# Reworked load order and early prefetch: weight tile 1, the input sum of squares, and the y reload for the output projection

A Trainium2 kernel in raw Bass, reviewed for correctness before it was run.

## The reference

~~~python
import jax, jax.numpy as jnp
from jax import lax
import numpy as np
D_MODEL = 2048
BATCH = 1
SEQ = 1024
DEPTH = 1
CHUNK = 64
EPS = 1e-6
NEG_INF = -1e30
A_HEADS = 6
A_DK = 128
A_DV = 128
A_QF = A_HEADS * A_DK
A_WIDTH = A_HEADS * A_DV
B_HEADS = 5
B_DH = 128
B_WIDTH = B_HEADS * B_DH
B_PREV_CHUNKS = 8
B_BAND = B_PREV_CHUNKS + 1
REL_CLIP = 128
C_HEADS = 5
C_DK = 64
C_DV = 128
C_QK = C_HEADS * C_DK
C_WIDTH = C_HEADS * C_DV
ROPE_BASE = 10000.0
D_MIX = A_WIDTH + B_WIDTH + C_WIDTH
SPLIT_SIZES = (A_QF, A_QF, A_WIDTH, A_WIDTH,
               B_WIDTH, B_WIDTH, B_WIDTH, B_WIDTH,
               C_QK, C_QK, C_WIDTH, C_WIDTH)
D_IN = 2 * A_QF + 2 * A_WIDTH + 4 * B_WIDTH + 2 * C_QK + 2 * C_WIDTH
kernel_name = "hybrid_hgrn2_bandattn_retention"
def rmsnorm(x, gain):
    x32 = x.astype(jnp.float32)
    y = x32 * lax.rsqrt(jnp.mean(x32 * x32, axis=-1, keepdims=True) + EPS)
    return (y * gain.astype(jnp.float32)).astype(x.dtype)
def split_columns(t):
    parts, start = [], 0
    for size in SPLIT_SIZES:
        parts.append(t[..., start:start + size])
        start += size
    return parts
def hgrn2_group(q, f_logit, i, lb, gain):
    f32 = jnp.float32
    bsz, s, _ = q.shape
    n = s // CHUNK
    lb = lb.astype(f32)
    z = f_logit.astype(f32)
    log_f = jnp.logaddexp(jnp.log(lb), jnp.log1p(-lb) + jax.nn.log_sigmoid(z))
    k = (1.0 - lb) * jax.nn.sigmoid(-z)
    q = jax.nn.silu(q.astype(f32)) * (A_DK ** -0.5)
    def to_chunks(t, d):
        return t.reshape(bsz, n, CHUNK, A_HEADS, d).transpose(1, 0, 3, 2, 4)
    qc, kc, gc = to_chunks(q, A_DK), to_chunks(k, A_DK), to_chunks(log_f, A_DK)
    vc = to_chunks(i.astype(f32), A_DV)
    causal = jnp.tril(jnp.ones((CHUNK, CHUNK), dtype=bool))
    def step(state, inp):
        qn, kn, vn, gn = inp
        b = jnp.cumsum(gn, axis=2)
        b_last = b[:, :, -1:, :]
        o_inter = jnp.einsum('bhtk,bhkv->bhtv', qn * jnp.exp(b), state)
        diff = b[:, :, :, None, :] - b[:, :, None, :, :]
        decay = jnp.exp(jnp.where(causal[:, :, None], diff, -jnp.inf))
        scores = jnp.einsum('bhtsk,bhsk->bhts', qn[:, :, :, None, :] * decay, kn)
        o = o_inter + jnp.einsum('bhts,bhsv->bhtv', scores, vn)
        new_state = (jnp.exp(b_last[:, :, 0, :])[..., None] * state
                     + jnp.einsum('bhsk,bhsv->bhkv', kn * jnp.exp(b_last - b), vn))
        return new_state, o
    s0 = jnp.zeros((bsz, A_HEADS, A_DK, A_DV), f32)
    _, o = lax.scan(step, s0, (qc, kc, vc, gc))
    o = o * lax.rsqrt(jnp.mean(o * o, axis=-1, keepdims=True) + EPS) * gain.astype(f32)
    return o.transpose(1, 0, 3, 2, 4).reshape(bsz, s, A_WIDTH)
def band_attention_group(q, k, v, rel_bias):
    f32 = jnp.float32
    bsz, s, _ = q.shape
    n = s // CHUNK
    def to_chunks(t):
        return t.reshape(bsz, n, CHUNK, B_HEADS, B_DH).transpose(0, 3, 1, 2, 4)
    qc, kc, vc = to_chunks(q), to_chunks(k), to_chunks(v)
    pad = ((0, 0), (0, 0), (B_PREV_CHUNKS, 0), (0, 0), (0, 0))
    band_idx = jnp.arange(n)[:, None] + jnp.arange(B_BAND)[None, :]
    k_band = jnp.pad(kc, pad)[:, :, band_idx].reshape(bsz, B_HEADS, n, B_BAND * CHUNK, B_DH)
    v_band = jnp.pad(vc, pad)[:, :, band_idx].reshape(bsz, B_HEADS, n, B_BAND * CHUNK, B_DH)
    q_pos = jnp.arange(CHUNK)
    k_pos = jnp.arange(B_BAND * CHUNK) - B_PREV_CHUNKS * CHUNK
    rel = q_pos[:, None] - k_pos[None, :]
    bias = rel_bias[:, jnp.clip(rel, -REL_CLIP, REL_CLIP) + REL_CLIP].astype(f32)
    valid = (jnp.arange(n)[:, None] + jnp.arange(B_BAND * CHUNK)[None, :] // CHUNK) >= B_PREV_CHUNKS
    scores = jnp.einsum('bhnqd,bhnkd->bhnqk', qc, k_band, preferred_element_type=f32)
    scores = scores * (B_DH ** -0.5) + bias[None, :, None]
    scores = jnp.where(valid[None, None, :, None, :], scores, NEG_INF)
    p = jax.nn.softmax(scores, axis=-1)
    o = jnp.einsum('bhnqk,bhnkd->bhnqd', p.astype(v_band.dtype), v_band, preferred_element_type=f32)
    return o.transpose(0, 2, 3, 1, 4).reshape(bsz, s, B_WIDTH)
def apply_rotary(t, cos, sin):
    t1, t2 = t[..., :C_DK // 2], t[..., C_DK // 2:]
    c, s = cos[None, :, None, :], sin[None, :, None, :]
    return jnp.concatenate([t1 * c - t2 * s, t1 * s + t2 * c], axis=-1)
def retention_group(q, k, v, cos, sin):
    f32 = jnp.float32
    bsz, s, _ = q.shape
    n = s // CHUNK
    q = apply_rotary(q.astype(f32).reshape(bsz, s, C_HEADS, C_DK), cos, sin)
    k = apply_rotary(k.astype(f32).reshape(bsz, s, C_HEADS, C_DK), cos, sin) * (C_DK ** -0.5)
    def to_chunks(t, d):
        return t.reshape(bsz, n, CHUNK, C_HEADS, d).transpose(0, 3, 1, 2, 4)
    qc, kc = to_chunks(q, C_DK), to_chunks(k, C_DK)
    vc = to_chunks(v.astype(f32).reshape(bsz, s, C_HEADS, C_DV), C_DV)
    log_gamma = jnp.log1p(-jnp.exp2(-5.0 - jnp.arange(C_HEADS, dtype=f32)))
    pos = jnp.arange(CHUNK, dtype=f32)
    rel = pos[:, None] - pos[None, :]
    decay_mask = jnp.where(rel >= 0, jnp.exp(log_gamma[:, None, None] * jnp.maximum(rel, 0.0)), 0.0)
    scores = jnp.einsum('bhnik,bhnjk->bhnij', qc, kc) * decay_mask[None, :, None]
    o_intra = jnp.einsum('bhnij,bhnjv->bhniv', scores, vc)
    k_dec = kc * jnp.exp(log_gamma[:, None] * (CHUNK - 1 - pos)[None, :])[None, :, None, :, None]
    d_state = jnp.einsum('bhnjk,bhnjv->bhnkv', k_dec, vc)
    chunk_decay = jnp.exp(log_gamma * CHUNK)[None, :, None, None]
    def step(state, ds):
        return chunk_decay * state + ds, state
    s0 = jnp.zeros((bsz, C_HEADS, C_DK, C_DV), f32)
    _, prev_state = lax.scan(step, s0, d_state.transpose(2, 0, 1, 3, 4))
    prev_state = prev_state.transpose(1, 2, 0, 3, 4)
    q_dec = qc * jnp.exp(log_gamma[:, None] * (pos + 1.0)[None, :])[None, :, None, :, None]
    o = o_intra + jnp.einsum('bhnik,bhnkv->bhniv', q_dec, prev_state)
    o = o * lax.rsqrt(jnp.mean(o * o, axis=-1, keepdims=True) + EPS)
    return o.transpose(0, 2, 3, 1, 4).reshape(bsz, s, C_WIDTH)
def hybrid_layer(x, w_in, norm_gain, lb, hgrn_gain, rel_bias, w_out, cos, sin):
    h = rmsnorm(x, norm_gain)
    proj = jnp.einsum('bsd,de->bse', h, w_in)
    aq, af, ai, ag, bq, bk, bv, bg, cq, ck, cv, cg = split_columns(proj)
    ya = hgrn2_group(aq, af, ai, lb, hgrn_gain).astype(x.dtype) * jax.nn.silu(ag)
    yb = band_attention_group(bq, bk, bv, rel_bias).astype(x.dtype) * jax.nn.silu(bg)
    yc = retention_group(cq, ck, cv, cos, sin).astype(x.dtype) * jax.nn.silu(cg)
    y = jnp.concatenate([ya, yb, yc], axis=-1)
    return x + jnp.einsum('bse,ed->bsd', y, w_out)
def setup_inputs(seed: int = 0) -> dict:
    key = jax.random.key(seed)
    ks = jax.random.split(key, 8)
    x = jax.random.normal(ks[0], (BATCH, SEQ, D_MODEL), jnp.float32)
    w_in = jax.random.normal(ks[1], (DEPTH, D_MODEL, D_IN), jnp.float32) * D_MODEL ** -0.5
    norm_gain = 1.0 + 0.05 * jax.random.normal(ks[2], (DEPTH, D_MODEL), jnp.float32)
    lb_logits = 0.5 * jax.random.normal(ks[3], (DEPTH, A_QF), jnp.float32)
    hgrn_norm_gain = 1.0 + 0.05 * jax.random.normal(ks[4], (DEPTH, A_DV), jnp.float32)
    rel_bias = 0.1 * jax.random.normal(ks[5], (DEPTH, B_HEADS, 2 * REL_CLIP + 1), jnp.float32)
    w_out = jax.random.normal(ks[6], (DEPTH, D_MIX, D_MODEL), jnp.float32) * D_MIX ** -0.5
    final_gain = 1.0 + 0.05 * jax.random.normal(ks[7], (D_MODEL,), jnp.float32)
    return {"x": x, "w_in": w_in, "norm_gain": norm_gain, "lb_logits": lb_logits,
            "hgrn_norm_gain": hgrn_norm_gain, "rel_bias": rel_bias, "w_out": w_out,
            "final_gain": final_gain}
def reference(x, w_in, norm_gain, lb_logits, hgrn_norm_gain, rel_bias, w_out, final_gain):
    s = x.shape[1]
    lb_all = jnp.cumsum(jax.nn.softmax(lb_logits.astype(jnp.float32), axis=0), axis=0)
    lb_all = lb_all - lb_all[0:1]
    inv_freq = ROPE_BASE ** (-jnp.linspace(0.0, 1.0, C_DK // 2, dtype=jnp.float32))
    ang = jnp.arange(s, dtype=jnp.float32)[:, None] * inv_freq[None, :]
    cos, sin = jnp.cos(ang), jnp.sin(ang)
    for layer in range(DEPTH):
        x = hybrid_layer(x, w_in[layer], norm_gain[layer], lb_all[layer], hgrn_norm_gain[layer],
                         rel_bias[layer], w_out[layer], cos, sin)
    return rmsnorm(x, final_gain)
_drawn_inputs = setup_inputs
def setup_inputs(seed=0):
    import zlib
    import numpy as np
    out = dict(_drawn_inputs(seed))
    spreads = {}
    factors = {'hgrn_norm_gain': 3.414, 'rel_bias': 29.628}
    for name, (base, spread) in spreads.items():
        noise = np.random.default_rng([zlib.crc32(name.encode()), seed]).standard_normal(out[name].shape)
        drawn = base * np.exp(spread * noise) if base else spread * noise
        out[name] = __import__('jax').numpy.asarray(drawn.astype(out[name].dtype))
    for name, factor in factors.items():
        out[name] = (out[name] * factor).astype(out[name].dtype)
    return out
~~~

## The kernel before

This version passed the check below.

Parts that the change does not touch are left out, as marked.

~~~python
from contextlib import ExitStack
import numpy as np
import concourse.bass as bass
from concourse import mybir
F32 = mybir.dt.float32
F32R = mybir.dt.float32r
I8 = mybir.dt.int8
ALU = mybir.AluOpType
ACT = mybir.ActivationFunctionType
AX_X = mybir.AxisListType.X
P = 128
D_MODEL, SEQ = 2048, 1024
KB = D_MODEL // P
GRAN = 4
NG = KB // GRAN
BLK = SEQ // P
HALF = 512
EPS = 1e-6
NEG_INF = -1e30
SAFE = 40.0
A_HEADS, A_DK = 6, 128
B_HEADS, B_DH, B_BAND = 5, 128, 5
C_HEADS, C_DK = 5, 64
REL = 2 * 128 + 1
BAND = B_BAND * P
A0, B0, C0 = 0, A_HEADS, A_HEADS + B_HEADS
UNITS = A_HEADS + B_HEADS + C_HEADS
TA, TB = 0, 4 * A_HEADS
TC = TB + 4 * B_HEADS
TO = TC + 3 * C_HEADS
TILES = TO + D_MODEL // P
LEVELS = [64, 32, 16, 8, 4, 2, 1]
NL = len(LEVELS)
WIDE = 2
# ... lines 35 to 40 left out
def shape_tables():
# ... lines 42 to 57 left out
    cos = np.tile(np.cos(ang).astype(np.float32).T, (4, 1))
    sin = np.tile(np.sin(ang).astype(np.float32).T, (4, 1))
# ... lines 60 to 69 left out
def build(nc, xT, w, gain, lbl, hgain, relb, fgain, ident_d, level_d, start_d, swap_d, rot_d, dec_d, outT):
    y_dram = nc.dram_tensor("y_scratch", (UNITS, P, SEQ), F32, kind="Internal").ap()
    rel_dram = nc.dram_tensor("rel_scratch", (B_HEADS, BAND + P), F32, kind="Internal").ap()
    with ExitStack() as ctx:
        def sb(name, shape, dt=F32):
            return ctx.enter_context(nc.sbuf_tensor(name, shape, dt))
        def sem(name):
            return ctx.enter_context(nc.semaphore(name))
# ... lines 78 to 108 left out
        CQK, CK, CQD, CSC, CST, CKT, CCOS, CSIN, CDEC = range(7, 16)
        LV = [LV0, LV1]
        bias = arena[:, BIAS, 0:BAND]
        BP, BT = [BP0, BP1], [BT0, BT1]
# ... lines 113 to 115 left out
        prj = [ctx.enter_context(nc.psum_tensor(f"prj{n}", [P, SEQ], F32)) for n in range(2)]
        mix = [ctx.enter_context(nc.psum_tensor(f"mix{n}", [P, SEQ], F32)) for n in range(2)]
# ... lines 118 to 171 left out
        y_ready = sem("y_ready")
        y_stored = sem("y_stored")
        bias_in = sem("bias_in")
        bias_ready = sem("bias_ready")
        p_max = sem("p_max")
        p_exp = sem("p_exp")
        p_inv = sem("p_inv")
        p_ready = sem("p_ready")
        ctab_in = sem("ctab_in")
        cdec_in = sem("cdec_in")
        c_zeroed = sem("c_zeroed")
        c_cos = sem("c_cos")
        c_rot = sem("c_rot")
        c_k = sem("c_k")
        c_qd = sem("c_qd")
        yl_in = [sem(f"yl_in{n}") for n in range(4)]
        yl_hi = sem("yl_hi")
        yl_lo = sem("yl_lo")
        xr_in = [sem(f"xr_in{n}") for n in range(2)]
        fin_log = sem("fin_log")
        fin_rstd = sem("fin_rstd")
        out_ready = sem("out_ready")
        out_stored = sem("out_stored")
        block = ctx.enter_context(nc.Block())
        XS = [T1, T2, T3, GATE]
        SQ = [VT, V]
        YS = [12, 13, 14, 15]
        @block.sync
        def _(sp):
            def load_x(d):
                if d >= 4:
                    sp.wait_ge(h_lo, d - 3)
                    sp.wait_ge(sq_ready, d - 3)
                sp.dma_start(arr(XS[d % 4]), xT[d]).then_inc(x_in[d % 4], 16)
            def load_w(g, first=False):
                for q in range(NG):
                    if not first:
                        sp.wait_ge(w_split, g * NG + (q + 1 - NG))
                    sp.dma_start(w_raw[q][:], w[g, :, q]).then_inc(w_in[q], 16)
            sp.dma_start(gain_sb[:], gain).then_inc(gain_in, 16)
            load_x(0)
            load_x(1)
            load_w(0, first=True)
            for d in range(2, 4):
                load_x(d)
            sp.dma_start(ident[:], ident_d).then_inc(const_in, 16)
            sp.dma_start(level_f32, level_d).then_inc(const_in, 16)
            sp.dma_start(start_f32, start_d).then_inc(const_in, 16)
            sp.dma_start(fgain_sb[:], fgain).then_inc(const_in, 16)
            sp.dma_start(hgain_sb[:], hgain).then_inc(const_in, 16)
            sp.dma_start(lb_all[:, 3, :], lbl).then_inc(const_in, 16)
            sp.dma_start(relrow, relb).then_inc(const_in, 16)
            for d in range(4, KB):
                load_x(d)
            with sp.Fori(1, TILES) as g:
                load_w(g)
            for half in range(2):
                cols = slice(half * HALF, half * HALF + HALF)
                for c in range(KB):
                    sp.wait_ge(out_ready, half * KB + c + 1)
                    sp.dma_start(outT[c][:, cols], arr(c)[:, cols]).then_inc(out_stored, 16)
            sp.wait_ge(out_stored, 2 * 16 * KB)
            sp.wait_ge(y_stored, 16 * UNITS)
        @block.gpsimd
        def _(pool):
            nc.gpsimd.memset(ones[:], 1.0).then_inc(ones_ready, 1)
            nc.gpsimd.memset(eps_sb[:], EPS).then_inc(ones_ready, 1)
            pool.wait_ge(ones_ready, 1)
            def split(g, first=False):
                for q in range(NG):
                    pool.wait_ge(w_in[q], 16 * g + 16)
                    if not first:
                        pool.wait_ge(w_used, g * NG + (q + 1 - NG))
# ... lines 245 to 250 left out
            split(0, first=True)
            with pool.Fori(1, TILES) as g:
                split(g)
        @block.tensor
        def _(pe):
            def nothing():
                pass
            def project(g, pair, free, stages, before=None):
                if free is not None:
                    pe.wait_ge(tile_evicted, free)
                for q in range(NG):
                    pe.wait_ge(w_split, g * NG + q + 1)
                    for kk in range(GRAN):
                        k = q * GRAN + kk
                        if before:
                            before(k)
                        for wt, mv in ((w_hi, mv_hi), (w_hi, mv_lo), (w_lo, mv_hi)):
                            for half in range(2):
                                cols = slice(half * HALF, half * HALF + HALF)
                                last = nc.tensor.matmul(
                                    prj[pair][:, cols], wt[q][:, kk, :], mv[:, k, cols],
                                    start=(k == 0 and wt is w_hi and mv is mv_hi),
                                    stop=(k == KB - 1 and wt is w_lo))
                    last.then_inc(w_used, 1)
                    stages[q]()
            def project_pair(g, pairs, ready, after_granule=nothing):
                for q in range(NG):
                    for kk in range(GRAN):
                        k = q * GRAN + kk
                        ready(k)
                        for t in range(2):
                            s = 2 * q + t
                            if kk == 0:
                                pe.wait_ge(w_split, g * NG + s + 1)
                            for wt, mv in ((w_hi, mv_hi), (w_hi, mv_lo), (w_lo, mv_hi)):
                                for half in range(2):
                                    cols = slice(half * HALF, half * HALF + HALF)
                                    last = nc.tensor.matmul(
                                        prj[pairs[t]][:, cols], wt[s % NG][:, kk, :], mv[:, k, cols],
                                        start=(k == 0 and wt is w_hi and mv is mv_hi),
                                        stop=(k == KB - 1 and wt is w_lo))
                            if kk == GRAN - 1:
                                last.then_inc(w_used, 1)
                    if q == 0:
                        after_granule()
            def project_last(g, pair, free, between):
                pe.wait_ge(tile_evicted, free)
                for half in range(2):
                    cols = slice(half * HALF, half * HALF + HALF)
                    for k in range(KB):
                        q, kk = k // GRAN, k % GRAN
                        if kk == 0 and half == 0:
                            pe.wait_ge(w_split, g * NG + q + 1)
                        if half == 1 and k == 6:
                            between()
                        for wt, mv in ((w_hi, mv_hi), (w_hi, mv_lo), (w_lo, mv_hi)):
                            last = nc.tensor.matmul(
                                prj[pair][:, cols], wt[q][:, kk, :], mv[:, k, cols],
                                start=(k == 0 and wt is w_hi and mv is mv_hi),
                                stop=(k == KB - 1 and wt is w_lo))
                    last.then_inc(half_done, 1)
            def fill(n, before):
                pe.wait_ge(drained[n], before)
            def transposes(n, src, wait, value, before):
                pe.wait_ge(const_in, 112)
# ... lines 316 to 356 left out
            def a_state(u):
                def stage():
                    pe.wait_ge(drained[1], A_M1 * u + 5)
                    pe.wait_ge(drained[0], A_M0 * u + 5)
                    for c in range(BLK - 1):
                        last = nc.tensor.matmul(mixb(1)[:, c, :], blocks(KDT)[:, c, :],
# ... lines 363 to 365 left out
            def a_out(u):
                def stage():
                    pe.wait_ge(drained[1], A_M1 * u + 6)
                    pe.wait_ge(qe_ready, u + 1)
                    fill(0, A_M0 * u + 5)
# ... lines 371 to 401 left out
            def b_ptr(i, p):
                pe.wait_ge(p_ready, BLK * i + p + 1)
                fill(1, M1_B + B_M1 * i + 2 * p)
                nk = min(p + 1, B_BAND)
# ... lines 406 to 427 left out
            def c_swap(i):
                def stage():
                    pe.wait_ge(tile_evicted, TC + 3 * i + 1)
                    if isinstance(i, int) and i == 0:
                        pe.wait_ge(ctab_in, 48)
                    fill(0, M0_C + C_M0 * i)
                    for half in range(2):
# ... lines 435 to 453 left out
            def c_state(i):
                def stage():
                    pe.wait_ge(drained[1], M1_C + C_M1 * i + 1)
                    fill(0, M0_C + C_M0 * i + 2)
                    kt = arena[:, CKT, 0:BLK * C_DK].rearrange("p (c k) -> p c k", c=BLK)
# ... lines 459 to 463 left out
            def c_out(i):
                def stage():
                    pe.wait_ge(drained[0], M0_C + C_M0 * i + 3)
                    pe.wait_ge(c_qd, i + 1)
                    fill(1, M1_C + C_M1 * i + 2)
# ... lines 469 to 472 left out
                            last = nc.tensor.matmul(mixb(1)[:, c, :], blocks(CST)[:, c, :],
                                                    blocks(CQD)[:, c, :], start=False, stop=True)
                    last.then_inc(filled[1], 1)
                return stage
            def c_ss(i):
                return sum_squares(0, A_HEADS + i + 1, M0_C + C_M0 * i + 3)
            def a_late(u):
                return [a_level(u, 5), a_level(u, 6), a_kdtr(u), a_state(u),
                        nothing, a_out(u), a_ss(u), nothing]
            def b_late(i):
                return [b_visit(i, 4), b_visit(i, 5), b_visit(i, 6), b_visit(i, 7),
                        b_visit(i, 8), b_visit(i, 9), nothing, nothing]
            def c_late(i):
                return [c_out(i), c_ss(i), nothing, nothing, nothing, nothing, nothing, nothing]
            none8 = [nothing] * 8
            def ones_product(cols):
                return nc.tensor.matmul(mix[0][:, cols], ones[:], rstd[:, cols], start=True, stop=True)
            def start_tiles():
                project_pair(0, (0, 1), lambda k: pe.wait_ge(h_lo, k + 1))
                pe.wait_ge(ones_ready, 1)
                pe.wait_ge(sq_added, KB)
                for half in range(2):
                    last = ones_product(slice(half * HALF, half * HALF + HALF))
                last.then_inc(ss_ready, 1)
                pe.wait_ge(rms_log, 1)
            def a_unit(u, late, start=False):
                g = 4 * u
                if start:
                    start_tiles()
                else:
                    project(g, 0, g - 1, late[0:4])
                    project(g + 1, 1, g, late[4:8])
                project(g + 2, 0, g + 1, [nothing, nothing, a_diag(u), a_level(u, 0)])
                project(g + 3, 1, g + 2, [a_level(u, 1), a_level(u, 2), a_level(u, 3), a_level(u, 4)])
            def b_unit(i, late):
                g = TB + 4 * i
                project(g, 0, g - 1, late[0:4])
                project(g + 1, 1, g, late[4:8])
                project(g + 2, 0, g + 1, none8[0:4])
                project(g + 3, 1, g + 2, [b_vtr_visit(i), b_visit(i, 1), b_visit(i, 2), b_visit(i, 3)])
            def b_vtr_visit(i):
                def stage():
                    b_vtr(i)()
                    b_visit(i, 0)()
                return stage
            def c_unit(i, late):
                g = TC + 3 * i
                project(g, 0, g, late[0:4])
                project(g + 1, 1, g, [nothing, c_swap(i), nothing, nothing])
                project(g + 2, 0, g + 1, [c_vtr_k(i), c_scores(i), c_state(i), nothing])
            def c_vtr_k(i):
                def stage():
# ... lines 525 to 527 left out
            a_unit(0, none8, start=True)
            with pe.Fori(1, A_HEADS) as u:
                a_unit(u, a_late(u - 1))
            b_unit(0, a_late(A_HEADS - 1))
# ... lines 532 to 541 left out
            pe.wait_ge(tile_evicted, TO)
            project_pair(TO, (1, 0), lambda k: pe.wait_ge(yl_lo, k + 1), c_ss(C_HEADS - 1))
            with pe.Fori(1, KB // 2 - 1) as j:
                project(TO + 2 * j, 1, TO + 2 * j - 1, none8[0:4])
                project(TO + 2 * j + 1, 0, TO + 2 * j, none8[0:4])
            project(TILES - 2, 1, TILES - 3, none8[0:4])
            def output_ss(half):
                pe.wait_ge(sq_added, 2 * KB + half)
                ones_product(slice(half * HALF, half * HALF + HALF)).then_inc(ss_ready, 1)
            def first_output_ss():
                fill(0, M0_O)
# ... lines 553 to 556 left out
        def _(act):
            def nothing():
                pass
            def exp(out, src, **kw):
# ... lines 561 to 563 left out
            def inv_rms(src, dst, count, log_done):
                act.wait_ge(ones_ready, 2)
                ln(dst, src, scale=1.0 / count, bias=eps_sb[:, 0:1]).then_inc(*log_done[0:2])
                act.wait_ge(log_done[0], log_done[2])
# ... lines 568 to 575 left out
            def copy_v(fills):
                act.wait_ge(filled[0], fills)
                nc.scalar.activation(arr(V), mix[0][:], ACT.Copy).then_inc(drained[0], 1)
            def store_y(u):
                act.wait_ge(y_ready, u + 1)
                act.dma_start(y_dram[u], arr(Y)).then_inc(y_stored, 16)
            nc.scalar.preload_act_table_set("natural_log_exp_and_others")
            act.wait_ge(gain_in, 16)
            for d in range(KB):
# ... lines 585 to 587 left out
                if d >= 2:
                    act.wait_ge(sq_added, d - 1)
                nc.scalar.activation(arr(SQ[d % 2]), arr(XS[d % 4]), ACT.Square).then_inc(sq_ready, 1)
            act.wait_ge(start_dve, 1)
            exp(lb_all[:, 0, :], lb_all[:, 0, :]).then_inc(lb_exp, 1)
            act.wait_ge(rel_wide, 2)
            act.dma_start(rel_dram, arena[0:B_HEADS, Y, 0:BAND + P]).then_inc(y_stored, 16)
            act.wait_ge(ss_ready, 1)
            inv_rms(mix[0][:], rstd[:], D_MODEL, (rms_log, 1, 1)).then_inc(rstd_ready, 1)
            def a_unit(u):
                act.wait_ge(z_clamped, u + 1)
                exp(arr(T2), arr(T2), scale=-1.0).then_inc(z_exp, 1)
                act.wait_ge(z_exp, u + 1)
                ln(arr(T3), arr(T2), bias=1.0).then_inc(z_log, 1)
                act.wait_ge(lb_copied, u + 1)
                ln(arr(B), arr(T2), scale=lb_now[:, 0, :], bias=1.0).then_inc(z_loglb, 1)
                act.wait_ge(z_log, u + 1)
                exp(arr(K), arr(T3), scale=-1.0).then_inc(z_sig, 1)
                sigmoid(2 * u)
                act.wait_ge(b_ready, 2 * u + 2)
                exp(arr(QE), arr(B)).then_inc(qe_exp, 1)
                exp(end_dec[:, :], blocks(B)[:, :, P - 1]).then_inc(end_ready, 1)
                act.wait_ge(kd_diff, u + 1)
                exp(arr(T3), arr(T3)).then_inc(kd_exp, 1)
                for n in range(NL):
                    if n == NL - 1:
# ... lines 614 to 616 left out
                act.wait_ge(filled[1], A_M1 * u + 5)
                nc.scalar.activation(arr(KDT), mix[1][:], ACT.Copy).then_inc(drained[1], 1)
                copy_v(A_M0 * u + 5)
                norm(u, 2 * u + 2, 0, A_M0 * u + 6, 1, A_M1 * u + 7)
                store_y(u)
            def norm(m, gate, n_o, o_fills, n_ss, ss_fills):
# ... lines 623 to 625 left out
                act.wait_ge(filled[n_ss], ss_fills)
                inv_rms(mix[n_ss][:], arr(T1), P, (drained[n_ss], 1, ss_fills)).then_inc(orms_ready, 1)
            with act.Fori(0, A_HEADS) as u:
                a_unit(u)
            def b_unit(i):
                act.wait_ge(drained[0], M0_B + B_M0 * i)
                act.dma_start(bias, bass.AP(tensor=rel_dram.tensor, offset=i * (BAND + P),
                                            ap=[[1, P], [1, BAND]])).then_inc(bias_in, 16)
                copy_v(M0_B + B_M0 * i + 1)
                for n in range(BLK + 2):
                    if n == 5:
                        sigmoid(2 * A_HEADS + i)
                    if n < BLK:
                        width = min(n + 1, B_BAND) * P
                        act.wait_ge(p_max, BLK * i + n + 1)
                        exp(arr(BP[n % 2])[:, 0:width], arr(BP[n % 2])[:, 0:width],
                            bias=row_max[:, n % 2, :], accum_out=row_sum[:, n % 2, :]).then_inc(p_exp, 1)
                    if 1 <= n <= BLK:
                        width = min(n, B_BAND) * P
                        act.wait_ge(filled[1], M1_B + B_M1 * i + 2 * n - 1)
                        nc.scalar.activation(arr(BT[(n - 1) % 2])[:, 0:width], mix[1][:, 0:width],
                                             ACT.Copy).then_inc(drained[1], 1)
                store_y(B0 + i)
            with act.Fori(0, B_HEADS) as i:
                b_unit(i)
            def c_unit(i, early_y=nothing, late_y=nothing):
                act.wait_ge(y_ready, C0 + i)
                act.dma_start(dec, dec_d[i]).then_inc(cdec_in, 16)
                act.wait_ge(c_rot, i + 1)
                act.wait_ge(c_zeroed, 2)
                nc.scalar.activation(arena[0:C_DK, CK, :], arena[C_DK:P, CQK, :], ACT.Copy,
                                     scale=C_DK ** -0.5).then_inc(c_k, 1)
                copy_v(M0_C + C_M0 * i + 2)
                early_y()
                sigmoid(2 * A_HEADS + B_HEADS + i)
                late_y()
                norm(A_HEADS + i, 2 * A_HEADS + B_HEADS + i + 1, 1, M1_C + C_M1 * i + 3, 0, M0_C + C_M0 * i + 4)
            def load_y(d):
                if d >= 4:
                    act.wait_ge(yl_lo, d - 3)
                act.dma_start(arr(YS[d % 4]), y_dram[d]).then_inc(yl_in[d % 4], 16)
            def y_hi(d, src):
                act.wait_ge(w_used, NG * (TO - 1) + d // GRAN + 1)
                nc.scalar.activation(mv_hi[:, d, :], src, ACT.Copy).then_inc(yl_hi, 1)
            def y_hi_loaded(d):
                act.wait_ge(yl_in[d % 4], 16 * (d // 4 + 1))
                y_hi(d, arr(YS[d % 4]))
            def early_y():
                act.wait_ge(drained[0], M0_C + C_M0 * (C_HEADS - 1) + 3)
                act.wait_ge(y_stored, 16 * UNITS)
                for d in range(4):
                    load_y(d)
                for d in range(12):
                    y_hi_loaded(d)
                    if d % 4 == 3:
                        for later in range(d + 1, min(d + 5, KB - 1)):
                            load_y(later)
            def late_y():
                for d in range(12, KB - 1):
                    y_hi_loaded(d)
            act.wait_ge(p_ready, BLK * B_HEADS)
            act.dma_start(arr(CCOS), rot_d[0]).then_inc(ctab_in, 16)
            act.dma_start(arr(CSIN), rot_d[1]).then_inc(ctab_in, 16)
            act.dma_start(swap, swap_d).then_inc(ctab_in, 16)
            with act.Fori(0, C_HEADS - 1) as i:
                c_unit(i)
                store_y(C0 + i)
            c_unit(C_HEADS - 1, early_y, late_y)
            act.wait_ge(y_ready, UNITS)
            y_hi(KB - 1, arr(Y))
            act.wait_ge(yl_lo, KB)
            for c in range(KB):
                act.dma_start(arr(c), xT[c]).then_inc(xr_in[c // 8], 16)
            with act.Fori(0, KB - 1) as c:
                act.wait_ge(tile_evicted, TO + c + 1)
                act.wait_ge(sq_added, KB + c)
                nc.scalar.activation(rstd[:], arr(c), ACT.Square).then_inc(sq_ready, 1)
            act.wait_ge(sq_added, 2 * KB - 1)
            for half in range(2):
                cols = slice(half * HALF, half * HALF + HALF)
                act.wait_ge(tile_evicted, TILES + half)
                nc.scalar.activation(rstd[:, cols], arr(KB - 1)[:, cols], ACT.Square).then_inc(sq_ready, 1)
                act.wait_ge(ss_ready, 2 + half)
                inv_rms(mix[0][:, cols], rstd[:, cols], D_MODEL,
                        (fin_log, 1, half + 1)).then_inc(fin_rstd, 1)
        @block.vector
        def _(dve):
# ... lines 713 to 726 left out
            def states(m, n, rows, st, fills, decay):
                dve.wait_ge(filled[n], fills)
                for c in range(BLK - 1):
# ... lines 730 to 739 left out
                    else:
                        new.then_inc(drained[n], 1)
            dve.wait_ge(gain_in, 16)
            for d in range(KB):
                dve.wait_ge(x_in[d % 4], 16 * (d // 4 + 1))
                dve.wait_ge(h_hi, d + 1)
                stt(out=mv_lo[:, d, :], in0=arr(XS[d % 4]), scalar=gain_sb[:, d:d + 1],
                    in1=mv_hi[:, d, :].bitcast(F32), op0=ALU.mult, op1=ALU.subtract).then_inc(h_lo, 1)
                dve.wait_ge(sq_ready, d + 1)
                if d == 0:
                    nc.vector.tensor_copy(rstd[:], arr(SQ[0])).then_inc(sq_added, 1)
                else:
                    dve.wait_ge(sq_added, d)
                    tt(rstd[:], rstd[:], arr(SQ[d % 2]), ALU.add).then_inc(sq_added, 1)
            dve.wait_ge(const_in, 112)
            nc.vector.tensor_copy(level[:], level_f32).then_inc(masks_ready, 1)
            nc.vector.tensor_copy(scan_mask[:], start_f32).then_inc(masks_ready, 1)
            dve.wait_ge(masks_ready, 2)
            tt(lb_all[:, 0, :], lb_all[:, 3, :], lb_all[:, 3, :], ALU.subtract).then_inc(start_dve, 1)
            nc.vector.tensor_copy(arena[0:B_HEADS, Y, 0:REL - 2], relrow[:, 1:REL - 1]).then_inc(rel_wide, 1)
            nc.vector.tensor_copy(arena[0:B_HEADS, Y, REL - 2:BAND + P],
                                  relrow[:, REL - 1:REL].to_broadcast([B_HEADS, BAND + P - REL + 2])
# ... lines 762 to 771 left out
            dve.wait_ge(start_dve, 6)
            dve.wait_ge(y_stored, 16)
            dve.wait_ge(rstd_ready, 1)
            dve.wait_ge(w_used, 2 * NG)
# ... lines 776 to 792 left out
            def lv_drain(u, n):
                m, size = n % 2, LEVELS[n]
                dve.wait_ge(filled[m], (A_M0 * u + 1 + n // 2) if m == 0 else (A_M1 * u + 2 + n // 2))
                dve.wait_ge(drained[1 - m], (A_M1 * u + 1 + n // 2) if m == 0 else (A_M0 * u + 1 + n // 2))
                if n < WIDE:
                    for early in range(0, P, 2 * size):
                        late = early + size
                        last = nc.vector.tensor_copy(blocks(SC)[early:early + size, :, late:late + size],
                                                     mixb(m)[early:early + size, :, late:late + size])
                    last.then_inc(drained[m], 1)
                    return
                nc.vector.memset(wait_pad[:], 0.0)
                nc.vector.copy_predicated(blocks(SC), level[:, n - WIDE:n - WIDE + 1, :].to_broadcast([P, BLK, P]),
                                          mixb(m)).then_inc(drained[m], 1)
            def a_unit(u):
                g = 4 * u
# ... lines 809 to 812 left out
                dve.wait_ge(z_clamped, u + 1)
                ts(arr(T1), arr(T1), SAFE, 0.0, ALU.add, ALU.min).then_inc(z_under, 1)
                dve.wait_ge(z_loglb, u + 1)
                dve.wait_ge(z_under, u + 1)
# ... lines 817 to 820 left out
                dve.wait_ge(z_sum, u + 1)
                tt(arr(T1), arr(T1), arr(T3), ALU.subtract).then_inc(logf_ready, 1)
                dve.wait_ge(z_sig, u + 1)
                stt(out=arr(K), in0=arr(T2), scalar=lb_now[:, 1, :], in1=arr(K), op0=ALU.mult,
# ... lines 825 to 832 left out
                ends = blocks(B)[:, :, P - 1:P].to_broadcast([P, BLK, P])
                tt(blocks(T3), ends, blocks(B), ALU.subtract).then_inc(kd_diff, 1)
                silu_evict(g + 1, 1, 2 * u)
                lv_diff_of(u, 0)
# ... lines 837 to 841 left out
                dve.wait_ge(kd_exp, u + 1)
                tt(arr(T3), arr(T3), arr(K), ALU.mult).then_inc(kd_ready, 1)
                lv_mult(u, 0)
                dve.wait_ge(filled[1], A_M1 * u + 1)
                tt(blocks(SC), mixb(1), ident[:, None, :].to_broadcast([P, BLK, P]),
                   ALU.mult).then_inc(drained[1], 1)
                lv_mult(u, 1)
                evict(g + 2, 0, VT).then_inc(tile_evicted, 1)
                for n in range(NL):
                    if n + 2 < NL:
# ... lines 852 to 862 left out
            def finish_y(u, m, gate, n, o_drain, scale):
                dve.wait_ge(orms_ready, m + 1)
                dve.wait_ge(y_stored, 16 * u + 16)
                stt(out=arr(Y), in0=mix[n][:], scalar=scale, in1=arr(T1), op0=ALU.mult,
                    op1=ALU.mult).then_inc(drained[n], 1)
                dve.wait_ge(drained[n], o_drain)
                dve.wait_ge(silu_done, gate)
                tt(arr(Y), arr(Y), arr(GATE), ALU.mult).then_inc(y_ready, 1)
            with dve.Fori(0, A_HEADS) as u:
                a_unit(u)
            def b_block(i, p):
# ... lines 874 to 878 left out
                stt(out=arr(BP[m])[:, 0:w], in0=mix[0][:, 0:w], scalar=B_DH ** -0.5,
                    in1=bias[:, 0:w][:, ::-1], op0=ALU.mult, op1=ALU.add).then_inc(drained[0], 1)
                dve.wait_ge(drained[0], M0_B + B_M0 * i + 2 + p)
                nc.vector.tensor_reduce(row_max[:, m, :], arr(BP[m])[:, 0:w], AX_X, ALU.max,
                                        negate=True).then_inc(p_max, 1)
# ... lines 884 to 886 left out
                ts(arr(BP[m])[:, 0:w], arr(BP[m])[:, 0:w], row_inv[:, m, :], None,
                   ALU.mult).then_inc(p_ready, 1)
            def b_out(i, p):
                dve.wait_ge(filled[1], M1_B + B_M1 * i + 2 * p + 2)
                nc.vector.tensor_copy(blocks(Y)[:, p, :], mixb(1)[:, 5, :]).then_inc(drained[1], 1)
            def b_unit(i):
                g = TB + 4 * i
# ... lines 894 to 897 left out
                nc.vector.memset(bias[P // 2:P, BAND - P // 2:BAND], NEG_INF).then_inc(bias_ready, 1)
                evict(g + 2, 0, VT).then_inc(tile_evicted, 1)
                dve.wait_ge(bias_ready, 2 * i + 2)
                dve.wait_ge(y_stored, 16 * (B0 + i) + 16)
                for n in range(BLK + 2):
                    if n >= 2:
# ... lines 904 to 909 left out
                dve.wait_ge(silu_done, 2 * A_HEADS + i + 1)
                dve.wait_ge(drained[1], M1_B + B_M1 * (i + 1))
                tt(arr(Y), arr(Y), arr(GATE), ALU.mult).then_inc(y_ready, 1)
            with dve.Fori(0, B_HEADS) as i:
                b_unit(i)
            def y_lo(d, src):
                dve.wait_ge(yl_hi, d + 1)
                tt(mv_lo[:, d, :], src, mv_hi[:, d, :].bitcast(F32), ALU.subtract).then_inc(yl_lo, 1)
            def y_lo_loaded(first, end):
                for d in range(first, end):
                    dve.wait_ge(yl_in[d % 4], 16 * (d // 4 + 1))
                    y_lo(d, arr(YS[d % 4]))
            def c_unit(i, last=False):
                g = TC + 3 * i
                heads = A_HEADS + i
                evict(g, 0, T1).then_inc(tile_evicted, 1)
                dve.wait_ge(tile_evicted, g + 1)
                tt(arr(T2), arr(T1), arr(CCOS), ALU.mult).then_inc(c_cos, 1)
                dve.wait_ge(filled[0], M0_C + C_M0 * i + 1)
                tt(arr(T3), mix[0][:], arr(CSIN), ALU.mult).then_inc(drained[0], 1)
                dve.wait_ge(c_cos, i + 1)
                dve.wait_ge(drained[0], M0_C + C_M0 * i + 1)
                tt(arr(CQK), arr(T2), arr(T3), ALU.add).then_inc(c_rot, 1)
                dve.wait_ge(c_rot, i + 1)
                dve.wait_ge(cdec_in, 16 * i + 16)
                tt(blocks(CQD), blocks(CQK), dec[:, None, P:2 * P].to_broadcast([P, BLK, P]),
                   ALU.mult).then_inc(c_qd, 1)
                evict(g + 1, 1, VT).then_inc(tile_evicted, 1)
                dve.wait_ge(filled[1], M1_C + C_M1 * i + 1)
                ts(arena[:, CKT, 0:BLK * C_DK].rearrange("p (c k) -> p c k", c=BLK),
                   mixb(1)[:, :, C_DK:P], dec[:, 2 * P:2 * P + 1], C_DK ** -0.5, ALU.mult,
                   ALU.mult).then_inc(drained[1], 1)
                dve.wait_ge(filled[1], M1_C + C_M1 * i + 2)
                tt(blocks(CSC), mixb(1), dec[:, None, 0:P].to_broadcast([P, BLK, P]),
                   ALU.mult).then_inc(drained[1], 1)
                states(heads, 0, C_DK, CST, M0_C + C_M0 * i + 3,
                       lambda c: dec[0:C_DK, 2 * P + 1:2 * P + 2])
                m = 2 * A_HEADS + B_HEADS + i
                if last:
                    y_lo_loaded(0, 12)
                silu_evict(g + 2, 0, m)
                silu_finish(m, GATE, 1.0)
                if last:
                    y_lo_loaded(12, KB - 1)
                finish_y(C0 + i, heads, m + 1, 1, M1_C + C_M1 * i + 3, 1.0)
            nc.vector.memset(arena[C_DK:P, CK, :], 0.0).then_inc(c_zeroed, 1)
            nc.vector.memset(arena[C_DK:P, CST, :], 0.0).then_inc(c_zeroed, 1)
            dve.wait_ge(ctab_in, 48)
            with dve.Fori(0, C_HEADS - 1) as i:
                c_unit(i)
            c_unit(C_HEADS - 1, last=True)
            dve.wait_ge(y_ready, UNITS)
            y_lo(KB - 1, arr(Y))
            def residual(c, pair, cols=slice(0, SEQ)):
                return tt(arr(c)[:, cols], prj[pair][:, cols], arr(c)[:, cols],
                          ALU.add).then_inc(tile_evicted, 1)
            def add_squares(c):
                dve.wait_ge(sq_ready, KB + c + 1)
                dve.wait_ge(sq_added, KB + c)
                tt(mix[1][:], mix[1][:], rstd[:], ALU.add).then_inc(sq_added, 1)
            def scale_half(half):
                cols = slice(half * HALF, half * HALF + HALF)
                dve.wait_ge(fin_rstd, half + 1)
                for c in range(KB):
# ... lines 974 to 979 left out
            dve.wait_ge(sq_ready, KB + 1)
            nc.vector.tensor_copy(mix[1][:], rstd[:]).then_inc(sq_added, 1)
            add_squares(1)
            dve.wait_ge(xr_in[1], 16 * 8)
            with dve.Fori(1, KB // 2 - 1) as j:
                for c, pair in ((2 * j, 1), (2 * j + 1, 0)):
                    dve.wait_ge(w_used, NG * (TO + c) + NG)
                    residual(c, pair)
                    add_squares(c)
            dve.wait_ge(w_used, NG * (TILES - 1))
            residual(KB - 2, 1)
            add_squares(KB - 2)
            for half in range(2):
# ... lines 993 to 995 left out
                dve.wait_ge(sq_ready, 2 * KB + half)
                dve.wait_ge(sq_added, 2 * KB - 1)
                tt(rstd[:, cols], mix[1][:, cols], rstd[:, cols], ALU.add).then_inc(sq_added, 1)
                if half == 1:
                    scale_half(0)
# ... lines 1001 to 1026 left out
def kernel(**inputs):
# ... lines 1028 to 1032 left out
    args = [nc.dram_tensor(f"in_{name}", a.shape, mybir.dt.from_np(a.dtype), kind="ExternalInput").ap()
            for name, a in arrays.items()]
    out = nc.dram_tensor("outT", (KB, P, SEQ), F32, kind="ExternalOutput").ap()
# ... lines 1036 to 1040 left out
~~~

## The change

The change hides latency at both ends of the kernel. At the start, SP queues the weights of tile 1 between the input loads, and the tensor engine computes the input sum of squares just before the last block of the first tile pair, so that the norm overlaps the matmuls. At the end, the stored y units are reloaded earlier, during the last retention unit, into arena slots whose data is already spent (`YS = [T3, CCOS, CSIN, VT]`). ACT and DVE interleave the high and low splits with that unit's remaining work.

~~~diff
--- before.py
+++ after.py
@@ -194,9 +194,9 @@
         out_stored = sem("out_stored")
         block = ctx.enter_context(nc.Block())
         XS = [T1, T2, T3, GATE]
         SQ = [VT, V]
-        YS = [12, 13, 14, 15]
+        YS = [T3, CCOS, CSIN, VT]
         @block.sync
         def _(sp):
             def load_x(d):
                 if d >= 4:
@@ -220,11 +220,14 @@
             sp.dma_start(fgain_sb[:], fgain).then_inc(const_in, 16)
             sp.dma_start(hgain_sb[:], hgain).then_inc(const_in, 16)
             sp.dma_start(lb_all[:, 3, :], lbl).then_inc(const_in, 16)
             sp.dma_start(relrow, relb).then_inc(const_in, 16)
-            for d in range(4, KB):
+            for d in range(4, 8):
                 load_x(d)
-            with sp.Fori(1, TILES) as g:
+            load_w(1)
+            for d in range(8, KB):
+                load_x(d)
+            with sp.Fori(2, TILES) as g:
                 load_w(g)
             for half in range(2):
                 cols = slice(half * HALF, half * HALF + HALF)
                 for c in range(KB):
@@ -272,15 +275,17 @@
                                     start=(k == 0 and wt is w_hi and mv is mv_hi),
                                     stop=(k == KB - 1 and wt is w_lo))
                     last.then_inc(w_used, 1)
                     stages[q]()
-            def project_pair(g, pairs, ready, after_granule=nothing):
+            def project_pair(g, pairs, ready, after_granule=nothing, before_last=nothing):
                 for q in range(NG):
                     for kk in range(GRAN):
                         k = q * GRAN + kk
                         ready(k)
                         for t in range(2):
                             s = 2 * q + t
+                            if k == KB - 1 and t == 1:
+                                before_last()
                             if kk == 0:
                                 pe.wait_ge(w_split, g * NG + s + 1)
                             for wt, mv in ((w_hi, mv_hi), (w_hi, mv_lo), (w_lo, mv_hi)):
                                 for half in range(2):
@@ -487,14 +492,15 @@
             none8 = [nothing] * 8
             def ones_product(cols):
                 return nc.tensor.matmul(mix[0][:, cols], ones[:], rstd[:, cols], start=True, stop=True)
             def start_tiles():
-                project_pair(0, (0, 1), lambda k: pe.wait_ge(h_lo, k + 1))
-                pe.wait_ge(ones_ready, 1)
-                pe.wait_ge(sq_added, KB)
-                for half in range(2):
-                    last = ones_product(slice(half * HALF, half * HALF + HALF))
-                last.then_inc(ss_ready, 1)
+                def input_ss():
+                    pe.wait_ge(ones_ready, 1)
+                    pe.wait_ge(sq_added, KB)
+                    for half in range(2):
+                        last = ones_product(slice(half * HALF, half * HALF + HALF))
+                    last.then_inc(ss_ready, 1)
+                project_pair(0, (0, 1), lambda k: pe.wait_ge(h_lo, k + 1), before_last=input_ss)
                 pe.wait_ge(rms_log, 1)
             def a_unit(u, late, start=False):
                 g = 4 * u
                 if start:
@@ -647,15 +653,16 @@
                                              ACT.Copy).then_inc(drained[1], 1)
                 store_y(B0 + i)
             with act.Fori(0, B_HEADS) as i:
                 b_unit(i)
-            def c_unit(i, early_y=nothing, late_y=nothing):
+            def c_unit(i, first_y=nothing, early_y=nothing, late_y=nothing):
                 act.wait_ge(y_ready, C0 + i)
                 act.dma_start(dec, dec_d[i]).then_inc(cdec_in, 16)
                 act.wait_ge(c_rot, i + 1)
                 act.wait_ge(c_zeroed, 2)
                 nc.scalar.activation(arena[0:C_DK, CK, :], arena[C_DK:P, CQK, :], ACT.Copy,
                                      scale=C_DK ** -0.5).then_inc(c_k, 1)
+                first_y()
                 copy_v(M0_C + C_M0 * i + 2)
                 early_y()
                 sigmoid(2 * A_HEADS + B_HEADS + i)
                 late_y()
@@ -669,29 +676,29 @@
                 nc.scalar.activation(mv_hi[:, d, :], src, ACT.Copy).then_inc(yl_hi, 1)
             def y_hi_loaded(d):
                 act.wait_ge(yl_in[d % 4], 16 * (d // 4 + 1))
                 y_hi(d, arr(YS[d % 4]))
+            def first_y():
+                act.wait_ge(y_stored, 16 * UNITS)
+                for d in range(3):
+                    load_y(d)
             def early_y():
-                act.wait_ge(drained[0], M0_C + C_M0 * (C_HEADS - 1) + 3)
-                act.wait_ge(y_stored, 16 * UNITS)
-                for d in range(4):
-                    load_y(d)
-                for d in range(12):
+                load_y(3)
+                for d in range(8):
                     y_hi_loaded(d)
                     if d % 4 == 3:
-                        for later in range(d + 1, min(d + 5, KB - 1)):
+                        for later in range(d + 1, d + 5):
                             load_y(later)
             def late_y():
-                for d in range(12, KB - 1):
+                for d in range(8, KB - 1):
                     y_hi_loaded(d)
-            act.wait_ge(p_ready, BLK * B_HEADS)
-            act.dma_start(arr(CCOS), rot_d[0]).then_inc(ctab_in, 16)
-            act.dma_start(arr(CSIN), rot_d[1]).then_inc(ctab_in, 16)
-            act.dma_start(swap, swap_d).then_inc(ctab_in, 16)
+                    if d == 11:
+                        for later in range(12, KB - 1):
+                            load_y(later)
             with act.Fori(0, C_HEADS - 1) as i:
                 c_unit(i)
                 store_y(C0 + i)
-            c_unit(C_HEADS - 1, early_y, late_y)
+            c_unit(C_HEADS - 1, first_y, early_y, late_y)
             act.wait_ge(y_ready, UNITS)
             y_hi(KB - 1, arr(Y))
             act.wait_ge(yl_lo, KB)
             for c in range(KB):
@@ -941,17 +948,19 @@
                    ALU.mult).then_inc(drained[1], 1)
                 dve.wait_ge(filled[1], M1_C + C_M1 * i + 2)
                 tt(blocks(CSC), mixb(1), dec[:, None, 0:P].to_broadcast([P, BLK, P]),
                    ALU.mult).then_inc(drained[1], 1)
+                if last:
+                    y_lo_loaded(0, 4)
                 states(heads, 0, C_DK, CST, M0_C + C_M0 * i + 3,
                        lambda c: dec[0:C_DK, 2 * P + 1:2 * P + 2])
                 m = 2 * A_HEADS + B_HEADS + i
                 if last:
-                    y_lo_loaded(0, 12)
+                    y_lo_loaded(4, 8)
                 silu_evict(g + 2, 0, m)
                 silu_finish(m, GATE, 1.0)
                 if last:
-                    y_lo_loaded(12, KB - 1)
+                    y_lo_loaded(8, KB - 1)
                 finish_y(C0 + i, heads, m + 1, 1, M1_C + C_M1 * i + 3, 1.0)
             nc.vector.memset(arena[C_DK:P, CK, :], 0.0).then_inc(c_zeroed, 1)
             nc.vector.memset(arena[C_DK:P, CST, :], 0.0).then_inc(c_zeroed, 1)
             dve.wait_ge(ctab_in, 48)
~~~

## The check

The check is the build for the chip, then a run in the instruction-level simulator with its race detector on. The run must end, and the outputs must be finite and agree with the reference within bounds. The ways it can end:

A. it passes
B. a data race: two accesses to the same memory (SBUF, PSUM or DRAM) that nothing orders, a PSUM bank conflict among them
C. a semaphore race: a wait that different increments can meet, or an increment or clear that is not ordered with a wait and can change what the wait sees
D. deadlock or hang: instructions wait on each other for ever, whether the build finds the cycle, the simulator stops, or the run times out
E. NaN or inf turns up in an output or on the way
F. wrong values: finite, but they differ from the reference by more than the check allows
G. a read of memory that was never written or still holds another tile's data, or an access out of bounds
H. the build refuses the kernel: no space, an operand or instruction that the hardware rules do not allow, or a check of the builder such as low-precision accumulation
I. the chip stops the program with an error

## The review, before the run

**Start, SP order.** `load_w(1)` now sits between `load_x(7)` and `load_x(8)`. Its waits are `w_split >= 4 + (q + 1 - 4)`, that is 1 to 4. `split(0, first=True)` supplies these with no wait on `w_used`, so SP is not blocked by PE. `Fori(2, TILES)` continues with the right trip, and each `w_in[q]` still receives 16 per tile. Safe.

**Start, PE order.** `input_ss` runs at k = 15, t = 1 and waits for `sq_added >= 16`. DVE reaches that count from `x_in`, `h_hi` and `sq_ready`, none of which needs PE here. It writes `mix[0]`, while the open accumulation groups lie in `prj`. Its `last` is local to the nested function, so the `w_used` increment stays on the projection matmul. `rms_log` is still awaited afterwards. Safe.

**YS slots, first use.**
- `first_y` comes after ACT's `act.wait_ge(c_rot, i + 1)`. The `c_rot` add reads T3 and follows the reads of CCOS and CSIN through `c_cos` and `drained[0]`, so these slots are spent in the last unit.
- VT is loaded after `copy_v`, whose `filled[0]` wait covers PE's transposes.
- `y_stored >= 16 * UNITS` is 256: one rel store plus units 0 to 14, 16 DMAs of 16. Exact, and already issued.

**YS rotation.** `load_y(d)` for d >= 4 waits for `yl_lo >= d - 3`. `early_y` requests 4–7 after d = 3 and 8–11 after d = 7; `late_y` requests 12–14 after d = 11. DVE's order 0–3, `states`, 4–7, silu, 8–14 matches this without a cycle. Whether the silu helpers touch T3 lies in lines not shown, so a small race chance remains there.

**Rotary tables: the place that deserves the least trust.** The hunk that edits `late_y` also deletes four lines before the C loop: `act.wait_ge(p_ready, BLK * B_HEADS)` and the three DMAs into `arr(CCOS)`, `arr(CSIN)` and `swap`, each with `.then_inc(ctab_in, 16)`. No added line issues them again. The hunk offsets (0, 3, 5, 6, 7, 7) add up, so no insertion is hidden between the hunks.

Those three DMAs gave exactly 3 × 16 = 48, the value both consumers await. The consumers remain:
- DVE: `dve.wait_ge(ctab_in, 48)` just before `with dve.Fori(0, C_HEADS - 1) as i:`
- PE: `pe.wait_ge(ctab_in, 48)` in `c_swap(0)`

After the change `ctab_in` stays at 0. The A and B units finish as before, and DVE issues the two `c_zeroed` memsets. It then waits for ever.

The other engines follow:
- `evict(TC, ...)` never runs, so `tile_evicted` stays at TC = 44 and PE stops in `c_swap(0)` at `tile_evicted >= 45`.
- ACT passes `y_ready >= C0`, loads `dec`, and stops at `c_rot >= 1`.
- GpSimd stops on `w_used`, and SP on `w_split`.

No engine can progress. The new reuse of CCOS, CSIN, T3 and VT is never reached. The stale table slots are not read either, because the surviving wait guards every read, so this appears as a hang and not as wrong values or an unwritten read.

**Removed `p_ready` wait.** It ordered the CCOS and CSIN loads behind the B units. With the loads gone it protects nothing; the `dec` load has its own `y_ready` wait.

**Numerics, shapes, dtypes.** The same instructions run on the same shapes, with no new operand forms. No build refusal is expected.

Chances: A 1%, B 1%, C 1%, D 95%, E 0%, F 0%, G 1%, H 1%, I 0%.

Forecast: D

## The result

The version deadlocked.

~~~text
DeadlockException: Deadlock detected!
simulate(): machine quiescent with 6 timeline(s) still parked — deadlock:
  core 0 I-271: parked on SemWait { wait: SyncWait { sync_type: semaphore, id: 112, ant_name: Some("w_used"), wait_mode: sem_ge_reg, wait_value: None, wait_reg: Some("Pool_tmp_268") }, receive_overhead_ns: 35 }
  core 0 I-273: parked on DeviceAcquire { device: Engine { engine: Pool, component: WAIT_STAGE }, role: OTHER, parts: DeviceParts { mask: 65535, mode: 0 } }
  core 0 I-2870: parked on SemWait { wait: SyncWait { sync_type: semaphore, id: 113, ant_name: Some("tile_evicted"), wait_mode: sem_ge_imm, wait_value: Some(45), wait_reg: None }, receive_overhead_ns: 12 }
  core 0 I-4497: parked on SemWait { wait: SyncWait { sync_type: semaphore, id: 172, ant_name: Some("c_rot"), wait_mode: sem_ge_reg, wait_value: None, wait_reg: Some("Activation_tmp_4494") }, receive_overhead_ns: 4 }
  core 0 I-5242: parked on SemWait { wait: SyncWait { sync_type: semaphore, id: 168, ant_name: Some("ctab_in"), wait_mode: sem_ge_imm, wait_value: Some(48), wait_reg: None }, receive_overhead_ns: 11 }
  core 0 I-5579: parked on SemWait { wait: SyncWait { sync_type: semaphore, id: 111, ant_name: Some("w_split"), wait_mode: sem_ge_reg, wait_value: None, wait_reg: Some("SP_tmp_135") }, receive_overhead_ns: 0 }
  The program has branches, so an instruction said to be still to come may never run.
  Core 0: DVE is stuck at I-5242 (RegisterMove, just before kernel.py:725): ctab_in (Sem168) is 0 and must be >= 48. Nothing found on this core adds to it.
  Core 0: PE is stuck at I-2870 (EventSemaphore, just before kernel.py:441): tile_evicted (Sem113) is 44 and must be >= 45. DVE I-5255 (TensorTensor, kernel.py:725) would add 1, but comes 3 instructions after I-5242, where DVE is stuck; 12 more instructions would add to it.
  Core 0: SP is stuck at I-5579 (FusedRegOps, just before kernel.py:210): w_split (Sem111) is 186 and must be >= 187. PL I-257 (TensorTensor, kernel.py:252) adds 1 on each pass of its loop, and PL is stuck in that loop at I-271; 3 more instructions would add to it.
  Core 0: ACT is stuck at I-4497 (EventSemaphore, just before kernel.py:662): c_rot (Sem172) is 0 and must be >= 1. DVE I-5270 (TensorTensor, kernel.py:939) would add 1, but comes 10 instructions after I-5242, where DVE is stuck; 1 more instruction would add to it.
  Core 0: PL is stuck at I-271 (TensorTensor, kernel.py:248): w_used (Sem112) is 182 and must be >= 183. PE I-2897 (Matmult, kernel.py:273) would add 1, but comes 26 instructions after I-2870, where PE is stuck; 37 more instructions would add to it.
~~~

## The repair

A later version passed the same check. Against the failing version:

~~~diff
--- before.py
+++ after.py
@@ -688,18 +688,22 @@
                     if d % 4 == 3:
                         for later in range(d + 1, d + 5):
                             load_y(later)
             def late_y():
                 for d in range(8, KB - 1):
                     y_hi_loaded(d)
                     if d == 11:
                         for later in range(12, KB - 1):
                             load_y(later)
+            act.wait_ge(p_ready, BLK * B_HEADS)
+            act.dma_start(arr(CCOS), rot_d[0]).then_inc(ctab_in, 16)
+            act.dma_start(arr(CSIN), rot_d[1]).then_inc(ctab_in, 16)
+            act.dma_start(swap, swap_d).then_inc(ctab_in, 16)
             with act.Fori(0, C_HEADS - 1) as i:
                 c_unit(i)
                 store_y(C0 + i)
             c_unit(C_HEADS - 1, first_y, early_y, late_y)
             act.wait_ge(y_ready, UNITS)
             y_hi(KB - 1, arr(Y))
             act.wait_ge(yl_lo, KB)
             for c in range(KB):
                 act.dma_start(arr(c), xT[c]).then_inc(xr_in[c // 8], 16)
~~~

## Why

**The fault.** The hunk around `late_y` removes four lines that stood on ACT between the B loop and the C loop:

- `act.wait_ge(p_ready, BLK * B_HEADS)`
- `act.dma_start(arr(CCOS), rot_d[0]).then_inc(ctab_in, 16)`
- `act.dma_start(arr(CSIN), rot_d[1]).then_inc(ctab_in, 16)`
- `act.dma_start(swap, swap_d).then_inc(ctab_in, 16)`

The three DMAs were the only source of `ctab_in`, giving 3 × 16 = 48. Both consumers stay: DVE's `dve.wait_ge(ctab_in, 48)` and, in `c_swap`, `pe.wait_ge(ctab_in, 48)`. After the change the semaphore can only be 0.

**How the message comes about.** All A and B units finish, so `tile_evicted` reaches TC = 24 + 20 = 44. What follows is a chain with a missing producer at its end, not a circle.

- DVE, in code order: the two `c_zeroed` memsets, the `ctab_in` wait, then the C loop. It stops at the wait: "ctab_in (Sem168) is 0 and must be >= 48. Nothing found on this core adds to it."
- PE projects tile 44 in full (`w_used` = 180) and two granules of tile 45 (182). The stage after the second granule is `c_swap(0)`, whose first wait is `tile_evicted >= 45`. The `evict(g, 0, T1)` that would supply it stands after DVE's wait. PE never reaches its own `ctab_in` wait.
- ACT enters the first C unit and waits for `c_rot >= 1`, an increment that also stands after DVE's wait.
- GpSimd waits for `w_used >= 183`. From 4g + q − 3 = 183 this is tile 46, granule 2, so 186 splits are done.
- SP waits for `w_split >= 187`, one more than those 186.

The sixth parked timeline is a second Pool instruction, I-273, waiting for Pool's wait stage.

**The repair.** It restores the four lines at their old place and changes nothing else. The three DMAs cure the fault: they bring `ctab_in` to 48 and also load the data that the waits protect. Dropping the waits instead would only move the failure, because nothing would then write `swap` or load the rotary tables (not run).

The restored `p_ready` wait adds nothing to `ctab_in`. It holds the loads until every B block's probabilities are scaled. Whether the loads would be safe without it is not shown: ACT's `store_y` for the last B unit, just before it, already waits for `y_ready` >= 11, but no run omits only the `p_ready` wait.

**What has nothing to do with it.** The repaired version keeps `load_w(1)`, `input_ss`, the new `YS`, `first_y`, and the new splits in `early_y`, `late_y` and `y_lo_loaded`, and it passes. None of these caused the deadlock. The failing run itself says nothing about the y reload, which it never reached; the repaired run covers it.

## On a chip

A chip should hang as well: the program holds a wait for 48 on a semaphore that no remaining instruction increments, and the Trainium skill's "Debugging Trainium Hangs" page names unsatisfiable semaphore waits as a cause of kernel hangs. This rests on the code and that page; no run on a chip is shown.

## The review in hindsight

The review named both the cause and the letter. The deciding step was to treat the deleted lines as producers and look for their consumers: "No added line issues them again", followed by the sum "exactly 3 × 16 = 48, the value both consumers await". It also used the hunk offsets to rule out a re-insertion in unprinted lines between hunks, which made the conclusion firm rather than likely.

Its prediction of the other engines agrees with the tool: PE at `tile_evicted >= 45`, ACT at `c_rot >= 1`, GpSimd on `w_used`, SP on `w_split`. It correctly put PE's stop at the first wait of `c_swap(0)`, before PE's own `ctab_in` wait.

It left one doubt open, whether the silu helpers touch T3 while y data sits there. Those lines are left out above; the passing repaired version, which keeps the same slots, reports no race there.

## What to carry to other kernels

When a change deletes lines, list every semaphore increment among them and search for the waits that still name that semaphore; the sum of the remaining increments must reach each wait value. Do this even where the same hunk adds unrelated lines: this one had 29 lines before and after, so its size gave no sign of the loss. In a deadlock report with many parked engines, start at the wait for which nothing is found that adds to it; the others here were stuck behind that one.
